# A change to a kernel

A Trainium2 kernel in raw Bass. Each change is traced through the code before it is run; then its result is given, and at the end why.

## The inputs

From the reference program:

~~~python
D_MODEL = 1024
BATCH = 1
SEQ = 256
DEPTH = 2
N_MEM = 256
EPS = 1e-6
MOBA_HEADS = 8
MOBA_HEAD_DIM = 64
MOBA_BLOCK = 256
MOBA_TOPK = 3
MOBA_Q_CHUNK = 64
A_WIDTH = MOBA_HEADS * MOBA_HEAD_DIM
POOL_WINDOWS = (2, 4, 8, 16)
POOL_GROUP = 128
POOL_WIDTH = POOL_GROUP * len(POOL_WINDOWS)
EV_IN = 3 * A_WIDTH + POOL_WIDTH
EV_MIX = A_WIDTH + POOL_WIDTH
SGU_GROUPS = 4
SGU_GROUP = 128
SGU_CHUNK = 128
SGU_WIDTH = SGU_GROUPS * SGU_GROUP
DN_HEADS = 4
DN_HEAD_DIM = 128
DN_WIDTH = DN_HEADS * DN_HEAD_DIM
DN_CONV = 4
DN_CHUNK = 64
OD_SPLITS = [2 * SGU_WIDTH, 2 * SGU_WIDTH + 3 * DN_WIDTH,
             2 * SGU_WIDTH + 4 * DN_WIDTH, 2 * SGU_WIDTH + 4 * DN_WIDTH + DN_HEADS]
OD_IN = 2 * SGU_WIDTH + 4 * DN_WIDTH + 2 * DN_HEADS
OD_MIX = SGU_WIDTH + DN_WIDTH
XATTN_HEADS = 4
XATTN_HEAD_DIM = D_MODEL // XATTN_HEADS
D_FF = 256 * ((8 * D_MODEL // 3 + 255) // 256)
FFN_CONV = 3
N_EVEN = (DEPTH + 1) // 2
N_ODD = DEPTH // 2
RET_HEADS = 4
RET_DK = 256
NSA_HD = 64
def setup_inputs(seed=0):
    out = dict(first_inputs(seed))
    for name, value in second_inputs(seed + 1).items():
        if name != "x":
            out[name + "_2"] = value
    return out
def setup_inputs(seed=0):
    import zlib
    import numpy as np
    out = dict(_drawn_inputs(seed))
    spreads = {}
    factors = {'mem_norm': 8.0,
     'norm_xattn': 8.0,
     'sgu_ln_g': 8.0,
     'sgu_ln_b': 8.0,
     'sgu_b': 6.03,
     'dn_norm_g': 6.533,
     'norm_mix_g_2': 5.153,
     'cmp_pos_k_2': 8.0,
     'cmp_pos_v_2': 8.0,
     'norm_ffn_g_2': 5.214,
     'norm_final_g_2': 5.466}
    for name, (base, spread) in spreads.items():
        noise = np.random.default_rng([zlib.crc32(name.encode()), seed]).standard_normal(out[name].shape)
        drawn = base * np.exp(spread * noise) if base else spread * noise
        out[name] = __import__('jax').numpy.asarray(drawn.astype(out[name].dtype))
    for name, factor in factors.items():
        out[name] = (out[name] * factor).astype(out[name].dtype)
    return out
~~~

## The kernel

This version passes the check below. Parts that the changes do not touch are left out, as marked.

~~~python
from contextlib import ExitStack
import math
import numpy as np
import concourse.bass as bass
from concourse import mybir
F32 = mybir.dt.float32
F32R = mybir.dt.float32r
ALU = mybir.AluOpType
ACT = mybir.ActivationFunctionType
AX = mybir.AxisListType
P = 128
SEQ = 256
# ... lines 13 to 18 left out
A_HEADS, A_DIM = 8, 64
# ... lines 20 to 24 left out
FF_UNITS = D_FF // 256
# ... lines 26 to 28 left out
NSA_HEADS, NSA_GROUPS, NSA_HD = 16, 2, 64
CMP_LEN, CMP_STRIDE = 32, 16
N_CMP = (SEQ - CMP_LEN) // CMP_STRIDE + 1
# ... lines 32 to 42 left out
HELD = 4
# ... lines 44 to 49 left out
    at, table = 0, {}
# ... lines 51 to 54 left out
def constants():
# ... lines 56 to 71 left out
    for g, w in enumerate(POOL_WINDOWS):
# ... lines 73 to 79 left out
    end = np.arange(N_CMP) * CMP_STRIDE + CMP_LEN - 1
    c["fold"] = np.tile(np.eye(32), (4, 1))
    c["cmpmask"] = np.stack([(t * P + i)[:, None] >= end[None, :] for t in range(TT)], 1).reshape(P, -1)
# ... lines 83 to 90 left out
    same = (i[:, None] // DN_CHUNK) == (i[None, :] // DN_CHUNK)
# ... lines 92 to 99 left out
    row, col = i[:, None] % DN_CHUNK, np.arange(DN_CHUNK)[None, :]
# ... lines 101 to 105 left out
    at, table, parts = 0, {}, []
# ... lines 107 to 145 left out
    def after(self, name, i=0):
        return self.sem, i * len(self.names) + self.names.index(name) + 1
def build(nc, I, consts, out):
    ctx = ExitStack()
    with ctx:
# ... lines 151 to 168 left out
        sums = sb("sums", [P, 6, 2])
# ... lines 170 to 179 left out
        nothing = sb("nothing", [P, P + PIECE], F32R)
# ... lines 181 to 280 left out
        n_vc, o = at(o, 2, NSA_GROUPS, P)
        n_pc, o = at(o, TT, NSA_HEADS, 32)
        n_pcT, o = at(o, 4, SEQ)
# ... lines 284 to 311 left out
        bank = [ctx.enter_context(nc.psum_tensor(f"bank{b}", [P, 512], F32)) for b in range(8)]
# ... lines 313 to 354 left out
        p_ready = sem("p_ready")
# ... lines 356 to 390 left out
        def ffn_units(lst, tag, w_up, w_down):
            for j in range(FF_UNITS):
                unit(lst, f"{tag}up{j}", [
                    (lambda s, n=n: column_half(s, n), w_up[:, c:c + 256].rearrange("(k p) n -> p k n", p=P))
                    for n, c in enumerate((j * 256, D_FF + j * 256))])
            for j in range(DOWN_UNITS):
                rows(lst, f"{tag}down{j}", w_down, j * 512, min(4, FF_TILES - 4 * j))
        for L in range(2):
            if L == 0:
                for j, n in enumerate("qkvp"):
# ... lines 401 to 458 left out
        index = {name: n for n, name in enumerate(order)}
        landed_at, transfers = {}, [[0, 0] for _ in range(RING)]
        for n, (name, halves) in enumerate(units):
            for j, loads in enumerate(halves):
# ... lines 463 to 476 left out
        BEHIND_HEADS = {"2onsa0", "3onsa0"}
# ... lines 478 to 557 left out
        EARLY = 2
# ... lines 559 to 562 left out
        class Head:
            def __init__(self, key, seq, ring_at, **kw):
                self.key, self.seq, self.at, self.kw = key, seq, ring_at, kw
        HALVES = (slice(0, 64), slice(64, P))
        class Pair:
            def __init__(self, key, seq, ring_at, **kw):
                self.key, self.seq, self.at, self.kw = key, seq, ring_at, kw
                self.e0, self.pt0 = 2 * (ring_at % 3), 2 * (ring_at % 2)
                self.s_banks = kw.get("s_banks") or ((4, 5) if ring_at % 2 == 0 else (2, 3))
        def causal_block1():
            return [Pair(("A", m), m, m, n_exp=m, bias=(c_causal, c_causal), gates=None,
                         q=lambda par, t, m=m: e_qT[HALVES[par], m, t * P:(t + 1) * P],
                         k=lambda par, n, m=m: e_kT[HALVES[par], m, 0:n],
                         v=lambda par, j, m=m: e_v[:, j, (2 * m + par) * 64:(2 * m + par + 1) * 64],
                         half=m % 2, first=True, last=True, o_key=("AO", m // 2), o_first=m % 2 == 0, o_last=m % 2 == 1,
                         extra=None, s_banks=(6, 7) if m == 1 else None) for m in range(A_HEADS // 2)]
# ... lines 579 to 584 left out
        def nsa_heads(i):
            out = []
            gates = n_gate.rearrange("p t (a g) -> p a t g", g=3)
            for m in range(NSA_HEADS // 2):
                for b, (kk, vv) in enumerate(((n_ks, n_vs), (n_kw, n_vw))):
                    g, n = m // 4, 2 * m + b
                    out.append(Pair(("N", i, n), 12 + 16 * i + n, n, n_exp=4 + 16 * i + n,
                                    bias=(bias[:, 2 * m, :], bias[:, 2 * m + 1, :]), gates=gates[:, 2 * m:2 * m + 2, :, 1 + b],
                                    q=lambda par, t, m=m: n_qT[HALVES[par], m, t * P:(t + 1) * P],
                                    k=lambda par, w, kk=kk, g=g: kk[HALVES[par], g, 0:w],
                                    v=lambda par, j, vv=vv, g=g: vv[:, j, g, :],
                                    half=m % 2, first=b == 0, last=b == 1, o_key=("NO", i, m // 2),
                                    o_first=m % 2 == 0 and b == 0, o_last=m % 2 == 1 and b == 1, extra=m if b == 0 else None))
            out[1].s_banks = (6, 7)
            return out
        block = ctx.enter_context(nc.Block())
        @block.tensor
        def _(pe):
# ... lines 603 to 605 left out
            x_parts = (x_hi, x_lo)
# ... lines 607 to 674 left out
            def split_token_major(name, x_hi, x_lo, key=None, second_half=None, after=None, made=None, first=0, end=KT):
                b0 = 4 if name in BEHIND_HEADS else 2 * (index[name] % 2)
                n = VALUES if name in NARROW else PIECE
                for t in range(TT):
                    if first == 0:
                        B.take(pe, (name, "t", t), b0 + t)
                for k in range(first, end):
# ... lines 682 to 688 left out
                    if made:
                        B.wait_emptied(pe, made(k))
# ... lines 691 to 743 left out
                            hi, lo = x_hi[:, kt, t * P:(t + 1) * P], x_lo[:, kt, t * P:(t + 1) * P]
                            m = mm(bank[b][:, :], hi, view(w_hi), start=kt == 0, stop=False)
                            if t == 0:
                                m.then_inc(piece_started, 1)
                            mm(bank[b][:, :], lo, view(w_hi), start=False, stop=False)
                        low_piece(name, p)
                        for t in range(TT):
                            b = (b0 + 2 * n) % 4 + t
                            m = mm(bank[b][:, :], x_hi[:, kt, t * P:(t + 1) * P], view(w_lo), start=False, stop=kt == tiles - 1)
                            if kt == tiles - 1:
                                m.then_inc(full[b], 1)
            def channel_major(name, xT, tiles=4, width=512, **kw):
                if name in WIDE:
                    return split_wide(name)
                if name in SPLIT:
                    return split_channel_major(name, *xT, **kw)
                s, b0 = unit_at(name)
                w = ring[:, s, 0:KT * width].rearrange("p (k n) -> p k n", k=KT)
                for q in range(-(-tiles // 2)):
                    B.take(pe, (name, q), b0 + q)
                    for c in range(2 * q, min(2 * q + 2, tiles)):
                        for k in range(KT):
                            m = mm(bank[b0 + q][:, (c % 2) * SEQ:(c % 2 + 1) * SEQ], w[:, k, c * P:(c + 1) * P],
                                   xT[:, k, :], start=k == 0, stop=k == KT - 1)
                    m.then_inc(full[b0 + q], 1)
            def token_major(name, xT, c0=0, n=512, width=512, banks=None, **kw):
                if name in SPLIT:
                    return split_token_major(name, *xT, **kw)
                s, b0 = unit_at(name)
                w = ring[:, s, 0:KT * width].rearrange("p (k n) -> p k n", k=KT)
                for t in range(TT):
                    b = banks[t] if banks else b0 + t
                    B.take(pe, (name, "t", t), b)
                    for k in range(KT):
                        m = mm(bank[b][:, 0:n], xT[:, k, t * P:(t + 1) * P], w[:, k, c0:c0 + n],
                               start=k == 0, stop=k == KT - 1)
                    m.then_inc(full[b], 1)
            def turn_memory():
                for t in range(TT):
                    pe.wait_ge(xs_ready, t + 1)
                    for q in range(2):
                        B.take(pe, ("mem", "xT", t, q), 4 + 2 * t + q)
                        for k in range(4):
                            m = tr(bank[4 + 2 * t + q][:, k * P:(k + 1) * P], xs[:, t, (4 * q + k) * P:(4 * q + k + 1) * P],
                                   ident[:, :])
                        m.then_inc(full[4 + 2 * t + q], 1)
            def heads(hs, first=0, behind=None, between=None):
                n, ahead = len(hs), 0 if behind else 1
                scores(hs[first])
                for step in range(first, n + 3):
                    if step == n + 1 and between:
                        between()
                    if 0 <= step - 2 < n:
                        turn(hs[step - 2])
                    if step == first and behind:
                        behind()
                    if first < step + ahead < n:
                        scores(hs[step + ahead])
                    if step >= 3:
                        values(hs[step - 3])
            def scores(pair):
                kw = pair.kw
                for par in range(2):
                    B.take(pe, (pair.key, "S", par), pair.s_banks[par])
                for t, lo, hi in ((0, 0, P), (1, P, 384)):
                    for par in range(2):
                        b = pair.s_banks[par]
                        m = mm(bank[b][:, lo:hi], kw["q"](par, t), kw["k"](par, hi - lo), start=True, stop=True)
                        if t:
                            m.then_inc(full[b], 1)
            def turn(pair):
                pe.wait_ge(p_ready, pair.seq + 1)
                for par in range(2):
                    b = 6 * par
                    B.take(pe, (pair.key, "T", par), b)
                    for c in range(3):
                        m = tr(bank[b][:, c * P:(c + 1) * P], E[:, pair.e0 + par, c * P:(c + 1) * P], ident[:, :])
                    m.then_inc(full[b], 1)
            def values(pair):
                kw = pair.kw
                b, c = (7, 1)[kw["o_key"][-1] % 2], kw["half"] * SEQ
                if kw["o_first"]:
                    B.take(pe, kw["o_key"], b)
                first = kw["first"]
                if kw["extra"] == 0:
                    for t in range(TT):
                        B.wait_emptied(pe, ("pcT", 2 + pair.key[1], t))
                if kw["extra"] is not None:
                    a = 2 * kw["extra"]
                    mm(bank[b][:, c:c + SEQ], n_vc[:, a % 4 // 2, a // 8, :], n_pcT[:, a // 4, :], start=True, stop=False)
                    first = False
                for par in range(2):
                    B.wait_emptied(pe, (pair.key, "T", par))
                for j in range(2):
                    for par in range(2):
                        pt = turned[:, pair.pt0 + par, :]
                        m = mm(bank[b][HALVES[par], c + j * P:c + SEQ], kw["v"](par, j), pt[:, SEQ * j:SEQ * j + SEQ - j * P],
                               start=first and j == 0, stop=kw["last"] and j == 1)
                if kw["o_last"]:
                    m.then_inc(full[b], 1)
            def heads_cross(L, hs):
                turn_cross(hs[0])
                turn_cross(hs[1])
                for q in range(2):
                    B.wait_emptied(pe, (f"{L}xq1", q))
                scores_cross(hs[2])
                for j in range(2, 4):
                    for t in range(TT):
                        B.wait_emptied(pe, (f"{L}xkv{j}", "t", t))
                values_cross(hs[0])
                scores_cross(hs[3])
                values_cross(hs[1])
                for hd in hs[2:]:
                    turn_cross(hd)
                for hd in hs[2:]:
                    values_cross(hd)
            def scores_cross(hd):
                b, kw = 4 + hd.at % 2, hd.kw
                B.take(pe, (hd.key, "S"), b)
                for t in range(TT):
                    for j in range(2):
                        m = mm(bank[b][:, t * SEQ:(t + 1) * SEQ], kw["q"](t, j), kw["k"](j), start=j == 0, stop=j == 1)
                m.then_inc(full[b], 1)
            def turn_cross(hd):
                pe.wait_ge(p_ready, hd.seq + 1)
                b = 6 * (hd.at % 2)
                B.take(pe, (hd.key, "T"), b)
                e = E[:, hd.at % 4, :]
                for t in range(TT):
                    for j in range(2):
                        m = tr(bank[b][:, j * SEQ + t * P:j * SEQ + (t + 1) * P],
                               e[:, t * SEQ + j * P:t * SEQ + (j + 1) * P], ident[:, :])
                m.then_inc(full[b], 1)
            def values_cross(hd):
                kw = hd.kw
                B.wait_emptied(pe, (hd.key, "T"))
                pt = turned_cross[:, hd.at % 2, :]
                b = (7, kw["o_bank"])[kw["o_key"][-1] % 2]
                B.take(pe, kw["o_key"], b)
# ... lines 883 to 906 left out
            def cross(L):
# ... lines 908 to 912 left out
                for j in range(2, 4):
                    token_major(f"{L}xkv{j}", (mem_hi, mem_lo))
                spread_rstd(f"{L}x")
                channel_major(f"{L}xq0", x_parts, key=f"{L}x")
# ... lines 917 to 922 left out
                channel_major(f"{L}xq1", x_parts, second_half=early_scores)
                heads_cross(L, cross_heads(L))
                key = f"{L}f"
                token_major(f"{L}xo0", x_parts, made=lambda k: ("XO", L, k // 2))
                token_major(f"{L}xo1", x_parts, after=lambda: turn_h(key, 0))
            def ffn(L, h_hi, h_lo):
                key = f"{L}f"
                channel_major(f"{L}up0", x_parts, key=key, second_half=lambda: turn_h(key, 1),
                              before_last=lambda: spread_rstd(key))
                for j in range(1, FF_UNITS):
                    channel_major(f"{L}up{j}", x_parts)
# ... lines 934 to 940 left out
            channel_major("eq", x_parts, key="0m", second_half=turn_x)
            spread_rstd("0m")
            channel_major("ek", x_parts)
            token_major("ev", x_parts, second_half=turn_rows, after=turn_memory)
# ... lines 945 to 950 left out
            for c, (t, n) in enumerate(CMP_TILES):
# ... lines 952 to 954 left out
            def early_heads():
# ... lines 956 to 958 left out
                for pair in causal_block1()[:EARLY]:
                    scores(pair)
            token_major("ep", x_parts, after=early_heads)
# ... lines 962 to 975 left out
            heads(causal_block1(), first=EARLY, behind=pooled)
# ... lines 977 to 982 left out
            token_major("0mix0", x_parts, made=lambda k: ("AO", k // 2) if k < 4 else ("poolout", k // 2 - 2))
            token_major("0mix1", x_parts)
# ... lines 985 to 1006 left out
            def turn_sums():
# ... lines 1008 to 1014 left out
                for j, c in enumerate((c_cum, c_total, c_chunk0, c_chunk1)):
                    m = mm(bank[5][:, 8 * j:8 * j + 8], c, small[:, 4, :], start=True, stop=True)
                m.then_inc(full[5], 1)
            def decay_rows(n, src, step):
                pe.wait_ge(*DV.after(step))
# ... lines 1020 to 1032 left out
            channel_major("odq", x_parts, key="1m", second_half=lambda: turn_h("1m", 1))
            spread_rstd("1m")
            channel_major("odk", x_parts)
# ... lines 1036 to 1052 left out
            channel_major("odv", x_parts)
            token_major("ozv", x_parts, second_half=square_sums, after=turn_sums)
            token_major("ozu", x_parts, second_half=rows_a, after=rows_b)
            token_major("odg", x_parts, second_half=keys, after=values_tokens)
# ... lines 1057 to 1164 left out
            token_major("1mix0", x_parts, after=turn_d_out, made=lambda k: ("dmixT", k))
            token_major("1mix1", x_parts)
            cross(1)
            ffn(1, f_hi, f_lo)
            for i in range(2):
                L = 2 + i
                key, ffn_key = f"{L}m", f"{L}f"
                channel_major(f"{L}qr0", x_parts, key=key, second_half=lambda: turn_h(key, 1))
                channel_major(f"{L}qr1", x_parts)
                for j in range(2):
                    channel_major(f"{L}kr{j}", x_parts)
                spread_rstd(key)
                for j in range(4):
                    token_major(f"{L}vr{j}", x_parts)
# ... lines 1179 to 1195 left out
                for a in range(RET_HEADS):
                    token_major(f"{L}gr{a}", x_parts)
# ... lines 1198 to 1208 left out
                token_major(f"{L}ma0", x_parts)
                turn_retention(RET_HEADS - 1)
                token_major(f"{L}ma1", x_parts)
# ... lines 1212 to 1215 left out
                channel_major(f"{L}kk", x_parts)
                channel_major(f"{L}qn0", x_parts)
# ... lines 1218 to 1238 left out
                    B.take(pe, ("kc", L), 4)
                    for c in range(2):
                        m = mm(bank[4][0:NSA_HD, 0:30], n_w2[:, 0, c, :], n_hT[:, 0, c, 0:30], start=c == 0, stop=c == 1)
                    m.then_inc(full[4], 1)
                    B.take(pe, ("vc", L), 5)
                    for g in range(2):
                        for c in range(2):
                            m = mm(bank[5][0:N_CMP, g * NSA_HD:(g + 1) * NSA_HD], n_hT[:, 1, c, g * N_CMP:(g + 1) * N_CMP], n_w2[:, 1, c, :],
                                   start=c == 0, stop=c == 1)
                    m.then_inc(full[5], 1)
                def compressed_scores():
                    B.wait_emptied(pe, ("kc", L))
                    for j in range(2):
                        for q in range(2):
                            B.wait_emptied(pe, (f"{L}qn{j}", q))
                    B.take(pe, ("csT", L), 6)
                    for g in range(NSA_GROUPS):
                        for c in range(4):
                            m = mm(bank[6][32 * c:32 * c + 32, g * SEQ:(g + 1) * SEQ], n_kc[:, g, :], n_qT[:, 4 * g + c, :],
                                   start=True, stop=True)
                    m.then_inc(full[6], 1)
                def turn_compressed_scores():
                    B.wait_emptied(pe, ("csT", L))
                    B.take(pe, ("cs", L), 7)
                    for g in range(NSA_GROUPS):
                        for t in range(TT):
                            m = tr(bank[7][:, (2 * g + t) * P:(2 * g + t + 1) * P], n_csT[:, g * SEQ + t * P:g * SEQ + (t + 1) * P], ident[:, :])
                    m.then_inc(full[7], 1)
                hidden_units(0)
                channel_major(f"{L}qn1", x_parts)
                hidden_units(1)
                token_major(f"{L}mb0", x_parts, second_half=turn_hidden, after=compressed)
                token_major(f"{L}vv", x_parts, second_half=compressed_scores, after=turn_compressed_scores)
                def early_heads():
                    B.wait_emptied(pe, (f"{L}kk", 1))
                    B.wait_emptied(pe, ("vc", L))
                    B.wait_emptied(pe, ("cs", L))
                    for t in range(TT):
                        B.wait_emptied(pe, (f"{L}vv", "t", t))
                    for pair in nsa_heads(i)[:EARLY]:
                        scores(pair)
                    pe.wait_ge(*ND.after("pc", i))
                    for t in range(TT):
                        b = B.uses[(f"{L}vv", "t", t)][0]
                        B.take(pe, ("pcT", L, t), b)
                        for q in range(4):
                            m = tr(bank[b][:, q * P:(q + 1) * P], n_pc[:, t, 4 * q:4 * q + 4, :].rearrange("p a b -> p (a b)"), ident[:, :])
                        m.then_inc(full[b], 1)
                token_major(f"{L}mb1", x_parts, after=early_heads)
                outputs = lambda k: ("NO", i, k // 2)
                heads(nsa_heads(i), first=EARLY, between=lambda: token_major(f"{L}onsa0", x_parts, made=outputs, end=1))
                def turn_mix(n):
                    for t in range(TT):
                        B.wait_emptied(pe, (f"{L}onsa{n}", "t", t))
                    for k in range(4 * n, 4 * n + 4):
                        b = 4 + k % 4
                        B.take(pe, ("mixT2", L, k), b)
                        for t in range(TT):
                            m = tr(bank[b][:, t * P:(t + 1) * P], xs[:, t, k * P:(k + 1) * P], ident[:, :])
                        m.then_inc(full[b], 1)
                token_major(f"{L}onsa0", x_parts, made=outputs, first=1)
                token_major(f"{L}onsa1", x_parts, after=lambda: turn_mix(0))
                token_major(f"{L}out0", x_parts, second_half=lambda: turn_mix(1), made=lambda k: ("mixT2", L, k))
                token_major(f"{L}out1", x_parts, after=lambda: turn_h(ffn_key, 0))
                ffn(L, g_hi, g_lo)
        @block.sync
        def _(sp):
            sp.dma_start(ident[:, :], consts[:, CONST["ident"][0]:CONST["ident"][0] + P]).then_inc(ident_loaded, 16)
            x_src = I["x"][0].rearrange("(t p) n -> p t n", p=P)
            sp.dma_start(h[:, :, 0:512], x_src[:, :, 0:512]).then_inc(x_loads, 16)
            sp.dma_start(first_weights, first_source).then_inc(first_quarter, 16)
            def half_free(name, j):
                if name in SPLIT:
                    sp.wait_ge(w_lo_ready, first_piece[name] + last_piece_of(name, j) + 1)
                else:
                    B.wait_full(sp, ("hid", int(name[0]), "kv".index(name[-1])))
            def short(name):
                return name in BY_ROWS and pieces(name) != PIECES
            def load_table():
                for j, name in enumerate(("bucket", "bucket_rev")):
                    c = CONST[name][0]
                    sp.dma_start(onehot[j][0:BUCKETS + 1, :], consts[0:BUCKETS + 1, c:c + 512]).then_inc(table_loads, 16)
                sp.dma_start(rel[0:BUCKETS, :], I["rel_bias_2"]).then_inc(table_loads, 16)
            def load_constants():
                for dst, name in ((c_pool.rearrange("p a b c -> p (a b c)"), "pool"), (c_causal, "causal"), (c_cum, "cum"),
                                  (c_total, "total"), (c_chunk0, "chunk0"), (c_chunk1, "chunk1"), (c_ones, "ones"),
                                  (c_dmask, "dmask"), (c_dmask_t, "dmask_t"), (c_upper, "upper")):
                    c, w = CONST[name]
                    sp.dma_start(dst, consts[:, c:c + w]).then_inc(const_loads, 16)
                c = CONST["level0"][0]
                sp.dma_start(c_level[:, 0:7, :].rearrange("p a b -> p (a b)"), consts[:, c:c + 7 * DN_CHUNK]).then_inc(const_loads, 16)
                sp.dma_start(e_poolw, I["pool_w"][0].rearrange("g c d -> c g d")).then_inc(const_loads, 16)
                sp.dma_start(wba[:, 0:KT * 8].rearrange("p (k n) -> p k n", n=8), I["od_w_in"][0][:, 3072:3080].rearrange("(k p) n -> p k n", p=P)).then_inc(const_loads, 16)
                sp.dma_start(dn_row[:, 0, :], I["dn_dt_bias"].broadcast_to([P, 4])).then_inc(const_loads, 16)
                sp.dma_start(dn_row[:, 1, :], I["dn_a_log"].broadcast_to([P, 4])).then_inc(const_loads, 16)
                sp.dma_start(dn_g[:, :], I["dn_norm_g"].broadcast_to([P, P])).then_inc(const_loads, 16)
                assert CONST_LOADS == 16
            for n, (name, halves) in enumerate(units):
                if n == RING:
                    sp.dma_start(i_mem, I["mem"][0].rearrange("(t p) n -> p t n", p=P)).then_inc(mem_loads, 16)
                if n == RING + 1:
                    load_constants()
                for j, loads in enumerate(halves):
                    if n == 0 and j == 1:
                        sp.dma_start(h[:, :, 512:D], x_src[:, :, 512:D]).then_inc(x_second, 16)
                    if n == RING and j == 1:
                        load_table()
                    if n >= RING:
                        before = units[n - RING][0]
                        for i in range(2):
                            if short(before) or i == j:
# ... lines 1350 to 1357 left out
        def _(pool):
# ... lines 1359 to 1377 left out
            def remainders(*names, first=0, end=None):
                for name in names:
                    for p in range(first, end or pieces(name)):
                        pool.wait_ge(w_hi_ready, first_piece[name] + (p + 1))
                        src, view = piece_of(name, index[name] % RING, p)
                        tt(view(w_lo), src, view(w_hi), ALU.subtract).then_inc(w_lo_ready, 1)
            remainders("eq")
            reciprocal_rms("0m")
            pool.drain()
            remainders("ek")
            reciprocal_rms("mem")
            remainders("ev", "ep")
# ... lines 1390 to 1398 left out
            pool.wait_ge(p_ready, causal_block1()[-1].seq + 1)
            remainders("0mix0", "0mix1", "0xkv0", "0xkv1", "0xkv2")
            reciprocal_rms("0x")
            remainders("0xkv3", "0xq0", "0xq1", "0xo0", "0xo1")
            def ffn(L):
                remainders(f"{L}up0")
                reciprocal_rms(f"{L}f")
                remainders(*[f"{L}up{j}" for j in range(1, FF_UNITS)], *[f"{L}down{j}" for j in range(DOWN_UNITS)])
            ffn(0)
            remainders("odq")
            reciprocal_rms("1m")
            remainders("odk", "odv", "ozv", "ozu")
            remainders("odg", end=HELD - 1)
# ... lines 1412 to 1415 left out
            remainders("odg", first=HELD - 1)
            pool.wait_ge(*DV.after("A"))
            for v in range(6):
                for t in range(TT):
                    if v == 2:
                        pool.wait_ge(*DV.after(f"T0{t}"))
                    elif v > 2:
                        B.wait_full(pool, ("X", v - 2, t))
                    w = np.s_[:, 4 * t:4 * t + 4, :]
                    tt(b_B[v % 2][w], b_A[w], c_level[:, v:v + 1, :].broadcast_to([P, 4, DN_CHUNK]), ALU.mult).then_inc(*DP.mark(f"B{v}{t}"))
                if v == 1:
                    for t in range(TT):
                        B.wait_emptied(pool, ("odg", "t", t))
                        v_ = d_gate[:, t, :].rearrange("p (a b) -> p a b", a=4)
                        m = tt(v_, v_, dn_g[:, :].rearrange("p (o n) -> p o n", o=1).broadcast_to([P, 4, P]), ALU.mult)
                    m.then_inc(*DP.mark("gate"))
                    B.wait_full(pool, ("vN", 1))
                    nc.gpsimd.memset(d_vn.rearrange("p e n -> p (e n)"), 0.0).then_inc(*DP.mark("zero_vn"))
            remainders("1mix0", end=HELD)
            for t in range(TT):
                pool.wait_ge(*DA.after(f"osq{t}"))
                w = np.s_[:, 22, 4 * t:4 * t + 4]
                ts(small[w], small[w], 1.0 / P, EPS, ALU.mult, ALU.add)
                pool.drain()
                tt(small[w], small[w], half[:, 0:4], ALU.pow).then_inc(*DP.mark(f"orstd{t}"))
            remainders("1mix0", first=HELD)
            remainders("1mix1", "1xkv0", "1xkv1", "1xkv2")
            reciprocal_rms("1x")
            remainders("1xkv3", "1xq0", "1xq1", "1xo0", "1xo1")
            ffn(1)
            for i in range(2):
                L = 2 + i
                remainders(f"{L}qr0")
                if i == 0:
                    reciprocal_rms("leave")
                    remainders(f"{L}qr1", f"{L}kr0", f"{L}kr1")
                    reciprocal_rms(f"{L}m")
                else:
                    reciprocal_rms(f"{L}m")
                    remainders(f"{L}qr1", f"{L}kr0", f"{L}kr1")
                remainders(f"{L}vr0")
                remainders(f"{L}vr1", f"{L}vr2", f"{L}vr3", f"{L}gr0")
                for a, following in enumerate((f"{L}gr1", f"{L}gr2", f"{L}gr3", f"{L}ma0")):
                    remainders(following, end=HELD - 1)
                    pool.wait_ge(gn_var, i * RET_HEADS + a + 1)
                    tt(mv[:, 2 * a:2 * a + 2, 1], mv[:, 2 * a:2 * a + 2, 1], half[:, 0:2], ALU.pow).then_inc(gn_rstd, 1)
                    remainders(following, first=HELD - 1)
                remainders(f"{L}ma1", f"{L}oret0", f"{L}oret1", f"{L}oret2", f"{L}oret3", f"{L}kk")
                remainders(f"{L}qn0", f"{L}qn1", f"{L}mb0", f"{L}vv", f"{L}mb1")
                pool.wait_ge(p_ready, nsa_heads(i)[-2].seq + 1)
                remainders(f"{L}onsa0", end=1)
                pool.wait_ge(p_ready, nsa_heads(i)[-1].seq + 1)
                remainders(f"{L}onsa0", first=1)
                remainders(f"{L}onsa1", f"{L}out0", f"{L}out1")
                ffn(L)
            pool.wait_ge(gain_loads, 32)
            for t in range(TT):
                B.wait_emptied(pool, ("3down", t, 0))
                tt(xs[:, t, 0:512], h[:, t, 0:512], gain_row[:, 0:512], ALU.mult).then_inc(gained, 1)
                reciprocal_rms(f"out{t}")
        @block.scalar
        def _(act):
            A = nc.scalar.activation
            def copy(o, i_, **kw):
                return A(o, i_, ACT.Copy, **kw)
            def round_weights(name, first=0, end=None, read=None):
                if name not in SPLIT:
                    return
                s = index[name] % RING
                known = set()
                for p in range(first, end or pieces(name)):
                    if name == "eq" and p < 2:
                        act.wait_ge(first_quarter, 16)
                    else:
                        fresh = [j for j in halves_of(name, p) if j not in known]
                        wait_landed(act, name, fresh)
                        known.update(fresh)
                    if read and p == HELD - 1:
                        B.wait_full(act, read)
                    elif first_piece[name] or p >= HELD:
                        act.wait_ge(piece_started, first_piece[name] + (p - HELD + 2))
                    src, view = piece_of(name, s, p)
                    copy(view(w_hi), src).then_inc(w_hi_ready, 1)
            def mixed_high(*name):
                for t in range(TT):
                    for q in range(2):
                        B.wait_full(act, (*name, t, q))
                        copy(x_hi[:, 4 * q:4 * q + 4, t * P:(t + 1) * P],
                             bank[4 + 2 * t + q][:, :].rearrange("p (a b) -> p a b", a=4)).then_inc(mixed_hi_ready, 1)
            def high_x(key, ks):
                z, g = NORMS.index(key), gains(key)
                for k in ks:
                    half_key, src = turned_bank(key, k)
                    B.wait_full(act, half_key)
                    copy(x_hi[:, k, :], src, scale=g(k)).then_inc(x_hi_ready, 1)
            def high_mix(L, ks):
                for k in ks:
                    B.wait_full(act, ("mixT2", L, k))
                    copy(x_hi[:, k, :], bank[4 + k % 4][:, 0:SEQ]).then_inc(mixed_hi_ready, 1)
            def first_unit(name, key, high=high_x):
                round_weights(name, 0, 1)
                high(key, (0, 1))
                round_weights(name, 1, 2)
                high(key, (2, 3))
                round_weights(name, 2, 5)
                high(key, (4, 5, 6, 7))
                round_weights(name, 5)
            def heads(hs, first=0, following=None):
                n = len(hs)
                for step in range(n + 4):
                    if step == n and following:
                        round_weights(following, 0, 1)
                    if first <= step - 1 < n:
                        exps(hs[step - 1])
                    if step == n + 1 and following:
                        round_weights(following, 1, HELD - 1)
                    if 2 <= step < n + 2:
                        probabilities(hs[step - 2])
                    if step >= 4:
                        round_output(hs[step - 4])
            def round_output(pair):
                if pair.kw["o_last"]:
                    key = pair.kw["o_key"]
                    b, q = B.uses[key][0], key[-1]
                    B.wait_full(act, key)
                    copy(x_hi[:, 2 * q:2 * q + 2, :], bank[b][:, :].rearrange("p (a b) -> p a b", a=2)).then_inc(o_rounded, 1)
            def exps(pair):
                for par in range(2):
                    r = pair.e0 + par
                    B.wait_emptied(act, (pair.key, "S", par))
                    for t, lo, hi in ((0, 0, P), (1, P, 384)):
                        m = A(E[:, r, lo:hi], E[:, r, lo:hi], ACT.Exp, bias=nmax[:, r, t:t + 1], scale=-1.0, accum_out=sums[:, r, t:t + 1])
                m.then_inc(exp_ready, 1)
            def probabilities(pair):
                for par in range(2):
                    B.wait_full(act, (pair.key, "T", par))
                    copy(turned[:, pair.pt0 + par, :], bank[6 * par][:, 0:384]).then_inc(empty[6 * par], 1)
            def heads_cross(hs):
                exps_cross(hs[0])
                exps_cross(hs[1])
                probabilities_cross(hs[0])
                probabilities_cross(hs[1])
                exps_cross(hs[2])
                exps_cross(hs[3])
                probabilities_cross(hs[2])
                probabilities_cross(hs[3])
            def exps_cross(hd):
                kw, r = hd.kw, hd.at % 4
                b = 4 + hd.at % 2
                act.wait_ge(max_ready, kw["n_max"] + 1)
                A(E[:, r, 0:SEQ], bank[b][:, 0:SEQ], ACT.Exp, bias=nmax[:, r, 0:1], accum_out=sums[:, r, 0:1])
                A(E[:, r, SEQ:512], bank[b][:, SEQ:512], ACT.Exp, bias=nmax[:, r, 1:2],
                  accum_out=sums[:, r, 1:2]).then_inc(empty[b], 1)
            def probabilities_cross(hd):
                B.wait_full(act, (hd.key, "T"))
                b = B.uses[(hd.key, "T")][0]
                copy(turned_cross[:, hd.at % 2, :], bank[b][:, :]).then_inc(empty[b], 1)
            def evacuate(key, dst, **kw):
                b = B.uses[key][0]
                B.wait_full(act, key)
                n = int(np.prod(dst.shape[1:]))
                src = bank[b][:, 0:n]
                if len(dst.shape) == 3:
                    src = src.rearrange("p (a b) -> p a b", a=dst.shape[1])
                f = kw.pop("func", ACT.Copy)
# ... lines 1581 to 1615 left out
            for pair in causal_block1()[:EARLY]:
                exps(pair)
            heads(causal_block1(), first=EARLY, following="0mix0")
# ... lines 1619 to 1635 left out
            def ffn_conv(L):
# ... lines 1637 to 1652 left out
                for j in range(FF_UNITS):
                    following = f"{L}up{j + 1}" if j + 1 < FF_UNITS else f"{L}down0"
                    if j == 0:
                        round_weights(following, 0, HELD)
                        last_tap(j, 0)
                        last_tap(j, 1)
                        round_weights(following, HELD, HELD + 1)
                        silu(j)
                        round_weights(following, HELD + 1)
                    else:
                        last_tap(j, 0)
                        round_weights(following, 0, 2)
                        silu(j)
                        round_weights(following, 2, HELD - 1 if j + 1 == FF_UNITS else HELD)
                        last_tap(j, 1)
                        round_weights(following, HELD - 1 if j + 1 == FF_UNITS else HELD)
# ... lines 1669 to 1772 left out
            for t in range(TT):
                evacuate(("u", t), d_u[:, 4 * t:4 * t + 4, :])
                for j, r in enumerate(CHUNKS):
# ... lines 1776 to 1793 left out
            for i in range(2):
# ... lines 1795 to 1808 left out
                for a, following in enumerate((f"{L}gr1", f"{L}gr2", f"{L}gr3", f"{L}ma0")):
                    round_weights(following, 0, HELD - 1)
# ... lines 1811 to 1814 left out
                    round_weights(following, HELD - 1)
# ... lines 1816 to 1831 left out
                for j, n in enumerate("kv"):
# ... lines 1833 to 1850 left out
                for par in range(2):
                    for g in range(2):
                        m = copy(n_kc[HALVES[par], g, 16 * par:16 * par + N_CMP], bank[4][0:NSA_HD, g * N_CMP:(g + 1) * N_CMP])
                m.then_inc(empty[4], 1)
                B.wait_full(act, ("vc", L))
                for r in range(4):
                    m = copy(n_vc[32 * r:32 * r + N_CMP, r // 2, :, r % 2 * 64:r % 2 * 64 + 64], bank[5][0:N_CMP, 0:P].rearrange("p (a b) -> p a b", a=2))
# ... lines 1858 to 1876 left out
                exps(nsa_heads(i)[0])
                for t in range(TT):
                    evacuate(("pcT", L, t), n_pcT[:, :, t * P:(t + 1) * P])
                exps(nsa_heads(i)[1])
                for t in range(TT):
                    evacuate((f"{L}mb1", "t", t), xs[:, t, 512:D], func=ACT.Copy, scale=rstd[:, t:t + 1])
                heads(nsa_heads(i), first=EARLY, following=f"{L}onsa0")
                round_weights(f"{L}onsa0", HELD - 1)
# ... lines 1885 to 1919 left out
        def _(dve):
# ... lines 1921 to 1937 left out
            def add_half(key, n):
                for t, k in enumerate(before_norm(key)[n]):
# ... lines 1940 to 2024 left out
            def heads(hs, out, made=0):
                n = len(hs)
                for step in range(made, n + 5):
                    if step < n:
                        maxima(hs[step])
                    if 0 <= step - 1 < n:
                        scale(hs[step - 1])
                    if step >= 5:
                        out(hs[step - 5])
# ... lines 2034 to 2041 left out
            def scale(pair):
# ... lines 2043 to 2052 left out
                m.then_inc(p_ready, 1)
# ... lines 2054 to 2066 left out
            def scale_cross(hd):
# ... lines 2068 to 2073 left out
                m.then_inc(p_ready, 1)
# ... lines 2075 to 2148 left out
            early = causal_block1()[:EARLY]
# ... lines 2150 to 2156 left out
            third = causal_block1()[EARLY]
# ... lines 2158 to 2168 left out
            heads(causal_block1(), store_mixed, made=EARLY + 1)
# ... lines 2170 to 2320 left out
            for dst, s, step in ((d_U, 12, "diag_a"), (d_T, 13, "diag_b")):
                tt(dst, eye, spread(S(s), P), ALU.mult).then_inc(*DV.mark(step))
            def shift(dst, n, mask, op, step):
# ... lines 2324 to 2328 left out
                nc.vector.tensor_copy(small[:, 22, 0:1], small[:, 15, 0:1]).then_inc(*DV.mark(step))
# ... lines 2330 to 2355 left out
            for t in range(TT):
                B.wait_full(dve, ("kk", t))
                for a in range(4):
                    c = 4 * t + a
                    for j, r in enumerate(CHUNKS):
# ... lines 2361 to 2457 left out
            for i in range(2):
# ... lines 2459 to 2461 left out
                for r in range(8):
# ... lines 2463 to 2466 left out
                    for n, table in enumerate((c_cos, c_sin)):
# ... lines 2468 to 2521 left out
                for v in (n_vc, n_pc):
# ... lines 2523 to 2543 left out
                for j, n in enumerate(("cmp_pos_k_2", "cmp_pos_v_2")):
# ... lines 2545 to 2551 left out
                for j, dst in enumerate((n_ks, n_kw)):
                    for g in range(NSA_GROUPS):
                        for par in range(2):
                            m = tt(dst[HALVES[par], g, :], bank[b][64 * g:64 * g + 64, j * SEQ:(j + 1) * SEQ],
# ... lines 2556 to 2592 left out
                heads(nsa_heads(i), store_mixed)
# ... lines 2594 to 2675 left out
~~~

## The check

Each version is built for the chip and then run in the instruction-level simulator with its race detector on. The run must end, and the outputs must be finite and agree with the reference within bounds. A version can fail by a data race, a semaphore race, a deadlock, NaN or inf, wrong values, a read of memory that it has not written, or a refusal by the build. The simulator fills memory that was never written with NaN and refuses most reads of bytes that still belong to an earlier tile.

## Change 1, to the kernel above

~~~diff
--- before.py
+++ after.py
@@ -829,8 +829,10 @@
                     for t in range(TT):
                         B.wait_emptied(pe, ("pcT", 2 + pair.key[1], t))
                 if kw["extra"] is not None:
-                    a = 2 * kw["extra"]
-                    mm(bank[b][:, c:c + SEQ], n_vc[:, a % 4 // 2, a // 8, :], n_pcT[:, a // 4, :], start=True, stop=False)
+                    m = kw["extra"]
+                    if m % 2 == 0:
+                        for j, r in enumerate(HALVES):
+                            mm(bank[b][:, j * SEQ:(j + 1) * SEQ], n_vc[r, j, m // 4, :], n_pcT[r, m // 2, :], start=j == 0, stop=False)
                     first = False
                 for par in range(2):
                     B.wait_emptied(pe, (pair.key, "T", par))
~~~

### Trace

1. The diff has one hunk, in `values(pair)` on the PE queue.
 - `a = 2 * kw["extra"]` becomes `m = kw["extra"]`.
 - One K=128 matmul per pair with `extra` becomes two K=64 matmuls, issued only for even `m`. They read `n_vc[r, j, m // 4, :]` and `n_pcT[r, m // 2, :]` with `r` in `HALVES`, and write `bank[b][:, 0:256]` and `bank[b][:, 256:512]`.
 - `start=True` becomes `start=j == 0`. Odd `m` issues nothing here; `first = False` stays.
 - Banks touched are 7 and 1. No semaphore, wait or tile changes.

2. Names. `m` is reassigned by `m = mm(bank[b][HALVES[par], ...` before `m.then_inc(full[b], 1)`, so the increment still sits on a matmul. `j` is rebound by `for j in range(2)`, and `r` is not used later. No stale name reaches an instruction.

3. Are the indices the same arithmetic? The old `a % 4 // 2` is 0 for even `m` and 1 for odd; `a // 8` is `m // 4`; `a // 4` is `m // 2`. The new code uses j=0 for the even pair and j=1 for the odd pair that follows. With m=0 the slices are [0, group 0, q 0] and [1, group 0, q 0], which the old code used at m=0 and m=1. With m=6 they are group 1, q 3, matching old m=6 and m=7.

4. Do the dropped K rows matter? The copy `n_vc[32 * r:32 * r + N_CMP, r // 2, :, r % 2 * 64:...]` fills plane 0 only in rows 0–63 and plane 1 only in rows 64–127. The loop `for v in (n_vc, n_pc):` precedes it, its body left out; the old full-row product was right only if the other rows contributed nothing. The K=64 halves therefore give the same sums, and they read a subset of the bytes read before.

5. Accumulation bits, pairs m=0 and m=1, bank 7. `B.take` happens at m=0, b=0. The j=0 matmul has start set and 128 output partitions, so it clears the bits of the whole 2 KiB bank in all four quadrants and writes columns 0–255. The j=1 matmul finds clear bits at columns 256–511, overwrites and sets them. The value matmuls of m=0 have `first` False and add. At m=1, b=0 `first` is again False, so by the bits alone they add onto columns 256–511. No later start clears the bank before `o_last`. For m=6 and 7 the same holds in bank 1.

6. Waits on operands. At m=0 the loop over `("pcT", 2 + pair.key[1], t)` precedes both reads of `n_pcT`, and those evacuations cover all four q planes. `n_vc` is read where it was read before, with its second plane one pair earlier, behind the same waits. That advance is harmless, because the copies into both planes come before the `pcT` evacuations on the ScalarE queue.

7. Are the two new matmuls ordered against each other in PSUM? Operands of j=0 start at partition 0 and have 64 rows, so they use the lower row groups. Operands of j=1 start at partition 64 and use the upper ones. They are different row tiles, issued back to back with no wait between them. Both outputs cover partitions 0–127 of one bank: disjoint columns, same bank and all the same quadrants.

8. The Trainium skill's PSUM page says different row tiles cannot access one bank at the same time, that software must synchronise them, and that two such TensorE writes raise a collision even though PE starts matmuls in program order. Its TensorE page says matmuls on different row groups run concurrently, starting about 4 ns apart. A 256-column stream lasts far longer, so the overlap is certain. Disjoint columns do not help, since the collision goes by bank and quadrant.

9. Does the old code do the same anywhere printed? `scores` also uses `HALVES[par]` for K=64 operands, but with `b = pair.s_banks[par]`, such as 4 and 5, one bank per row tile. The old extra matmul used K=128, a single tile. The value matmuls use K=128 and differ only in column halves, which may share a bank. The DeltaNet lines using `CHUNKS` are largely left out and settle nothing.

10. Weighing. Arithmetic, bits, waits and names hold. The fault found is step 7: two row tiles writing one bank with nothing ordering them, met first at i=0, m=0 in bank 7 and repeated for every even `m`. A PSUM bank conflict is forecast; the residual doubt is whether the detector separates row tiles on one queue.

Verdict before the run: it fails with a data race (chance of passing: 30 in 100).

### Result

The version failed with a data race.

~~~text
PsumBankConflict: PSUM bank conflict (core 0): PE WRITE(bank7) and the earlier PE WRITE(bank7) both use PSUM bank 7, partitions 0-31, and nothing orders them: the earlier instruction is PE instruction #7096 and engine PE is only synchronized with PE instructions through #7081. PSUM collision: two Tensor Engine matmuls from different row tiles (stationary operands at SBUF partitions 0 and 64, tiling mode 64x128) write the same PSUM bank quadrant (partitions 0-127 and 0-127) without ordering. The PE array runs different row tiles of one tiling mode concurrently; on trn2 this is NRT error 1004 (PSUM_COLLISION) at 4 or more fp32 columns per matmul and silently wrong sums at 1-2 columns.
Prior Instruction I-9258 :  PE Matmult wait:S[bank_empty1]>=48 out=[dt.float32@bank7_set:[[512, 128], [1, 256]]] in=[dt.float32@region_set+15616:[[23300, 64], [1, 256]], dt.float32@region_set+14080:[[23300, 64], [1, 128]]] start_tensor_calc=True stop_tensor_calc=False tile_size=(64, 128) tile_position=(0, 0) 
Current Instruction I-9259 :  PE Matmult out=[dt.float32@bank7_set+256:[[512, 128], [1, 256]]] in=[dt.float32@region_set+1506816:[[23300, 64], [1, 256]], dt.float32@region_set+1505536:[[23300, 64], [1, 128]]] start_tensor_calc=False stop_tensor_calc=False tile_size=(64, 128) tile_position=(64, 0) 
~~~

## Trying a fix

Step 7 found this: PE I-9258 reads partitions 0-63 and I-9259 partitions 64-127, both writing bank7 back to back. PE is synchronized only through #7081, before #7096. The even-`m` loop pairs them; a repair must separate them by real waits, as issuing each half in its own pair does.

~~~diff
--- before.py
+++ after.py
@@ -831,7 +831,6 @@
                 if kw["extra"] is not None:
                     m = kw["extra"]
-                    if m % 2 == 0:
-                        for j, r in enumerate(HALVES):
-                            mm(bank[b][:, j * SEQ:(j + 1) * SEQ], n_vc[r, j, m // 4, :], n_pcT[r, m // 2, :], start=j == 0, stop=False)
+                    r = HALVES[m % 2]
+                    mm(bank[b][:, c:c + SEQ], n_vc[r, m % 2, m // 4, :], n_pcT[r, m // 2, :], start=True, stop=False)
                     first = False
                 for par in range(2):
~~~

The K=64 products stay, but the lower and upper row tiles now lie two pairs apart. Between them `turn` takes banks 0 and 6 after copies of transposes issued behind the first product, so semaphores order them. At odd `m` the start clears bits of a finished column half only, as before the change. The remaining risk is the detector's view of a K=64 matmul followed by the K=128 value matmuls in the same bank; those are different tiling modes. Chance of passing: 85 in 100.

The patched version passed the check.

The pass confirms that the two K=64 halves, issued in their own pairs, no longer conflict; it was not run on a chip. The patch cures the fault and gives up the grouping at even `m`, its overlap and `start=j == 0`. "clears bits of a finished column half only" is false: the start clears the whole bank's bits, harmless as columns 256–511 are not begun. "a repair must separate them by real waits" is too strict: separate banks, or one full-height product as before the change, would also repair it. That `B.take` waits rests on left-out lines.

## Why change 1 failed

The deciding rule is on the Trainium skill's PSUM page: TensorE writes from different row tiles of one tiling mode may not meet in one bank and quadrant, and software has to order them. Before the change each product contracted all 128 partitions as a single row tile, so queue order was enough.

A chip is expected to show the fault too: that page records error 1004 for such writes at 4 or more fp32 columns, and here each has 256. This kernel on a chip: not run.

The trace in hindsight. The forecast was right, and by the real cause. Steps 7 and 8 decided it, and both hold.

The result settles the doubt in step 10: the checker does separate row tiles on one queue. Bank 7 matches step 10's place, since `o_key` ends in 0 for m=0. That the pair reported is the one at i=0, m=0 is likely; the message does not name the head pair.

Step 4 leaned on the left-out body of `for v in (n_vc, n_pc):` for the rows not copied. The patched version contracts the same K=64 halves and passed, which bears the equality of sums out. Step 6 is false in saying that the second plane is read one pair earlier: it is read two `Pair`s earlier, at (m=0, b=0) in place of (m=1, b=0). The order it relies on holds all the same. Step 5's start at j=0 alone was not run to its end, since the patched version starts every product. Step 9 left the `CHUNKS` lines open; the kernel before the change passed the same check with them, so the checker found no such conflict there.

To carry over. When one full-height matmul is split into partial-K matmuls on different partition halves, check that the pieces write different PSUM banks, or different quadrants of one bank, or are ordered by a wait or an explicit drain; disjoint columns and PE issue order do not separate row tiles of one tiling mode.
